# A change to a kernel

A Trainium2 kernel in raw Bass. Each change is traced through the code before it is run; then its result is given, and at the end why.

## The inputs

From the reference program:

~~~python
D_MODEL = 1024
BATCH = 1
SEQ = 512
DEPTH = 2
MEM_LEN = 256
EPS = 1e-6
N_EVEN = (DEPTH + 1) // 2
N_ODD = DEPTH // 2
HEAD_DIM = 64
SWA_Q_HEADS = (D_MODEL // 2) // HEAD_DIM
SWA_KV_HEADS = SWA_Q_HEADS // 4
WINDOW = 128
SWA_Q_COLS = SWA_Q_HEADS * HEAD_DIM
SWA_KV_COLS = SWA_KV_HEADS * HEAD_DIM
SWA_COLS = SWA_Q_COLS + 2 * SWA_KV_COLS
RWKV_HEADS = (D_MODEL // 2) // HEAD_DIM
RWKV_WIDTH = RWKV_HEADS * HEAD_DIM
RWKV_DECAY_RANK = 64
RWKV_A_RANK = 64
RWKV_GATE_RANK = 128
RWKV_COLS = 3 * RWKV_WIDTH + RWKV_DECAY_RANK + RWKV_A_RANK + RWKV_GATE_RANK
RWKV_LN_EPS = 64e-5
EVEN_IN_COLS = SWA_COLS + RWKV_COLS
EVEN_MIX_WIDTH = SWA_Q_COLS + RWKV_WIDTH
GLA_HEADS = 4
GLA_KEY_WIDTH = D_MODEL // 2
GLA_VAL_WIDTH = D_MODEL
GLA_DK = GLA_KEY_WIDTH // GLA_HEADS
GLA_DV = GLA_VAL_WIDTH // GLA_HEADS
GLA_GATE_RANK = 16
GLA_GATE_NORM = 16.0
GLA_CHUNK = 64
ODD_IN_COLS = 2 * GLA_KEY_WIDTH + 2 * GLA_VAL_WIDTH + GLA_GATE_RANK
XA_HEADS = 4
XA_HEAD_DIM = 128
~~~

The reference program's inputs, by name, type and shape:

~~~text
x: float32 [1, 512, 1024]
mem: float32 [1, 256, 1024]
norm_mix: float32 [2, 1024]
norm_xattn: float32 [2, 1024]
norm_moe: float32 [2, 1024]
norm_final: float32 [1024]
ev_w_in: float32 [1, 1024, 2560]
ev_sinks: float32 [1, 8]
ev_mu: float32 [1, 1792]
ev_w0: float32 [1, 512]
ev_w2: float32 [1, 64, 512]
ev_a0: float32 [1, 512]
ev_a2: float32 [1, 64, 512]
ev_g2: float32 [1, 128, 512]
ev_k_k: float32 [1, 512]
ev_k_a: float32 [1, 512]
ev_r_k: float32 [1, 8, 64]
ev_lnx_w: float32 [1, 512]
ev_lnx_b: float32 [1, 512]
ev_w_out: float32 [1, 1024, 1024]
od_w_in: float32 [1, 1024, 3088]
od_gate_up: float32 [1, 16, 512]
od_gate_b: float32 [1, 512]
od_onorm: float32 [1, 256]
od_w_out: float32 [1, 1024, 1024]
mem_norm: float32 [1024]
mem_wk: float32 [1024, 512]
mem_wv: float32 [1024, 512]
xa_wq: float32 [2, 1024, 512]
xa_wo: float32 [2, 512, 1024]
moe_w_group: float32 [2, 1024, 4]
moe_b_group: float32 [2, 4]
moe_w_expert: float32 [2, 1024, 32]
moe_b_expert: float32 [2, 32]
moe_w1: float32 [2, 32, 1024, 512]
moe_w3: float32 [2, 32, 1024, 512]
moe_w2: float32 [2, 32, 512, 1024]
~~~

## The kernel

This version passes the check below. Parts that the changes do not touch are left out, as marked.

~~~python
from contextlib import ExitStack
import concourse.bass as bass
from concourse import mybir
from concourse.alu_op_type import AluOpType as ALU
F32 = mybir.dt.float32
I32 = mybir.dt.int32
U32 = mybir.dt.uint32
ACT = mybir.ActivationFunctionType
AX = mybir.AxisListType
P = 128
SEQ, D, MEM = 512, 1024, 256
KD = D // P
TT = SEQ // P
MT = MEM // P
HD = 64
CH = 128
# ... lines 17 to 22 stand in the diff
GATE_NORM = 16.0
NEG = -1e30
# ... lines 25 to 40 left out
LOADS = [("ev_kvx", 0), ("ev_q", 2), ("ev_k", 1), ("ev_r", 2), ("ev_v", 0), ("ev_o0", 1), ("ev_o1", 0),
# ... lines 42 to 53 left out
SCORES_AT, TURN_AT, PV_AT, SUM_AT = (1, 6, 12, 18), (5, 11, 17, 22), (6, 12, 18, 23), (8, 11)
MEM_BANK = (0, 1, 4, 5)
SQUARES_ADDED = (1, KD, KD, KD, KD, KD)
LOGITS_AT = (3, 5, 7)
X_ORDER = (7, 1, 2, 3, 4, 5, 6, 0)
BONUS_BANK = (7, 6, 5, 7)
GATE_AT = (16, 17, 19, 20)
LORA_BANK = (2, 3, 4, 5, 6, 7, 2, 3)
SCORES = [(1, 0), (1, 1), (0, 0), (0, 1)]
TURN_BANK = (0, 2, 3, 0)
def use_of(name):
# ... lines 65 to 71 left out
class Steps:
    def __init__(self, eng, sem):
        self.eng, self.sem, self.n, self.base = eng, sem, 0, 0
    def did(self, ins):
        ins.then_inc(self.sem, 1)
        self.n += 1
    def settle(self):
        self.eng.wait_ge(self.sem, self.base + self.n)
    def then(self, ins):
        self.did(ins)
        self.settle()
# ... lines 83 to 88 left out
def halves(ap, l):
    blocks = ap.rearrange("p (b h w) -> p b h w", h=2, w=1 << l)
    return blocks[:, :, 0, :], blocks[:, :, 1, :]
def trunk(nc, a, hrows, out):
    with ExitStack() as ctx:
        KB = 1024
        cursor = [16512]
        def sb(name, shape, dt=F32, at=None):
            size = 4
            for n in shape[1:]:
                size *= n
            if at is None:
                at = cursor[0]
                cursor[0] += -(-size // 32) * 32
            return nc.alloc_sbuf_tensor_at(name, shape, dt, offset=at, align_bytes=4)
        XT = sb("XT", [P, KD, SEQ])
        HT_AT = cursor[0]
        HT = sb("HT", [P, KD, SEQ])
        RING = cursor[0]
# ... lines 108 to 110 left out
        WORK = cursor[0]
        cursor[0] += 72 * KB
        ident = sb("ident", [P, P])
        ones = sb("ones", [P, P])
        pair = sb("pair", [P, P])
        tri = sb("tri", [P, 2, P])
        level = sb("level", [P, LEVELS, P])
# ... lines 118 to 141 left out
        S3 = RING + 48 * KB
        sqT = sb("sqT", [P, 4, SEQ], at=S3)
        skT = sb("skT", [P, 5 * P], at=S3 + 8 * KB)
        sv = sb("sv", [P, 5, P], at=S3 + 8 * KB + 2560)
        smask = sb("smask", [P, 2, 2 * P], at=S3 + 14 * KB)
        sp = sb("sp", [P, 8, 2 * P], at=S3 + 16 * KB)
        spT = sb("spT", [P, 16 * P], at=S3 + 24 * KB)
        AR = sb("AR", [P, 4, 2, CH], at=S3)
        BT = sb("BT", [P, 4, CH], at=S3 + 4 * KB)
        KT = sb("KT", [P, 4, CH], at=S3 + 6 * KB)
        TOK = sb("TOK", [P, 4, 512], at=S3 + 8 * KB)
# ... lines 153 to 160 stand in the diff
        Us = sb("Us", [P, 4, 2, HD], at=HT_AT + 4 * KB)
        CS = sb("CS", [P, 4, CH], at=HT_AT + 6 * KB)
        Dp = sb("Dp", [P, 4, CH], at=WORK + 60 * KB)
        Em = sb("Em", [P, 4, CH], at=WORK + 62 * KB)
        Sn = sb("Sn", [P, 4, 2, HD], at=WORK + 64 * KB)
        Fm = sb("Fm", [P, 4, P], at=HT_AT)
        Sd = sb("Sd", [P, 4, P], at=HT_AT + 2 * KB)
        VC = sb("VC", [P, 4, CH], at=WORK + 68 * KB)
        Ep = sb("Ep", [P, 4, CH], at=WORK + 70 * KB)
        Epp = Dp
        GG = sb("GG", [P, 4, SEQ], at=RING + 40 * KB)
        KN = sb("KN", [P, 4, SEQ], at=S3 + 32 * KB)
        CS0 = sb("CS0", [P, 4, CH], at=S3 + 40 * KB)
        Dp0 = sb("Dp0", [P, 4, CH], at=S3 + 42 * KB)
        Em0 = sb("Em0", [P, 4, CH], at=WORK + 68 * KB)
        kmul = sb("kmul", [P, 2, SEQ], at=S3 + 44 * KB)
        RH = sb("RH", [P, 4, CH], at=WORK + 56 * KB)
        mid = small[:, 0, 0:4]
        pc = small[:, 1, 0:4]
        fc = small[:, 2, 0:4]
        fp = small[:, 8, 0:4]
# ... lines 182 to 250 left out
        nit, nitf = tab("nit", [P, 2], I32), tab("nitf", [P, 2])
        bei, bef = tab("bei", [P, NBLK], I32), tab("bef", [P, NBLK])
        idx = tab("idx", [P, NPAIR], I32)
# ... lines 254 to 266 left out
        ps = ctx.enter_context(nc.psum_tensor("ps", [P, 8, 512], F32))
        s = {n: ctx.enter_context(nc.semaphore(n)) for n in (
            "v_step", "a_step", "g_step",
            "ident_in", "consts", "gain_in", "par_in", "brow_in", "par_turned", "par_ready", "row_root", "row_diag", "x_turned", "lora_in",
            "xt_ready", "sq_ready", "scaled_a", "scaled_v", "og_silu", "sq_added", "sum_ready", "rstd_ready", "h_ready", "proj_done", "proj_taken", "res_done",
# ... lines 272 to 278 stand in the diff
            "hh_half", "wr_in", "mx_in", "mx_sq", "mx_added", "mx_sum", "mx_root", "mx_rs", "logit_done", "lt_in",
            "plan_v", "plan_a", "plan_p", "plan_g", "slot_hot", "rows_made", "slots_in", "h_turned", "h_taken", "h_stored",
# ... lines 281 to 288 left out
        def _(sp):
# ... lines 290 to 306 left out
            for h, name in enumerate(("ev_o0", "ev_o1")):
                w = a["ev_w_out"][0][:, 512 * h:512 * h + 512]
                dst = W8[dict(LOADS)[name]]
                sources[name] = [(dst[0:64, 0:4, :], w[0:256, :].rearrange("(j d) n -> d j n", d=HD)),
                                 (dst[64:128, 0:4, :], w[256:512, :].rearrange("(j d) n -> d j n", d=HD)),
                                 (dst[:, 4:8, :], w[512:1024, :].rearrange("(k p) n -> p k n", p=P))]
            def load(name):
                slot, _, former = use_of(name)
                if former:
                    sp.wait_ge(s[former[0]], former[1])
                for dst, src in sources[name]:
                    if len(dst.shape) == 3 and len(src.shape) == 2:
                        src = src.rearrange("(k p) n -> p k n", p=P)
                    sp.dma_start(dst, src).then_inc(w_loaded[slot], 16)
# ... lines 321 to 376 left out
            dst = out[0].rearrange("(t p) d -> t p d", p=P)
            for t in range(TT):
                sp.wait_ge(s["f_taken"], t + 1)
                sp.dma_start(dst[t], osb[:, t, :]).then_inc(s["out_stored"], 16)
            sp.wait_ge(s["out_stored"], 16 * TT)
        @block.gpsimd
        def _(pool):
# ... lines 384 to 400 left out
            for l in range(LEVELS):
                h = 1 << l
                half = level[:, l, :].rearrange("p (b h w) -> p b h w", h=2, w=h)[:, :, 1, :]
# ... lines 404 to 417 left out
            def even():
                def from_middle(c, t, CS=CS, Dp=Dp):
                    pool.wait_ge(s["ck_scan"], c + 1)
                    pool.sem_inc(s["go"], 1)
                    g.tensor_tensor(CS[:, :, :], CS[:, :, :], mid.unsqueeze(2).broadcast_to([P, 4, CH]), ALU.subtract).then_inc(s["ck_mid"], 1)
                    pool.wait_ge(s["ck_mid"], c + 1)
                    pool.sem_inc(s["go"], 1)
                    g.tensor_tensor(Dp[:, :, :], CS[:, :, :], SGt[:, :, t], ALU.subtract).then_inc(s["ck_cs"], 1)
# ... lines 426 to 429 left out
                def mask_keys(c, i):
                    q, r = SCORES[i]
                    part = MK[:, 2 * q:2 * q + 2, r, :, :].rearrange("p j x t -> p j (x t)")
# ... lines 433 to 442 stand in the diff
                for c in range(NCH):
                    t = slice((c + 1) * CH, (c + 2) * CH)
                    following = c + 1 < NCH
                    pool.wait_ge(s["ck_el"], c + 1)
                    pool.wait_ge(s["ck_y_in"], c + 1)
# ... lines 448 to 471 stand in the diff
                acc = squares[:, 0, :]
# ... lines 473 to 478 left out
            def odd():
                for c in range(NCH):
# ... lines 481 to 483 left out
                    g.tensor_tensor(yh, yh, grs[:, :, :].unsqueeze(2).broadcast_to([P, 4, 2, CH]), ALU.mult).then_inc(s["g_half"], 1)
# ... lines 485 to 531 left out
        def _(act):
# ... lines 533 to 545 left out
            for name, (c0, k) in PARAMS.items():
                if name == "norm_mix":
                    continue
                src = a[name]
                while len(src.shape) > 1:
                    src = src.rearrange({2: "a b -> (a b)", 3: "a b c -> (a b c)"}[len(src.shape)])
                act.dma_start(prow[c0:c0 + k, :], src.rearrange("(r p) -> r p", p=P)).then_inc(s["par_in"], 16)
# ... lines 553 to 560 left out
            def norm(src, squares, width):
                for k in range(KD):
                    sc.activation(squares[:, k, :], src[:, k, :], ACT.Square).then_inc(s["sq_ready"], 1)
                n["norm"] += 1
                factor(width)
            def scaled(dst, squares, weight, first, step=1):
                for k in range(KD):
                    act.wait_ge(s["xt_ready"], n["xt"] - 7 + k)
                    if k % step == 0:
                        sc.activation(dst[:, k, :], XT[:, k, :], ACT.Copy, scale=col(weight, first + k)).then_inc(s["scaled_a"], 1)
# ... lines 571 to 584 left out
            def inverse_root(dst, src, count, eps, sem=None, value=None):
# ... lines 586 to 592 left out
            def take(dst, src=None, last=True, func=ACT.Copy, **k):
                act.wait_ge(s["proj_done"], n["proj"] + 1)
                if src is None:
                    src = ps[:, n["proj"] % 2, :]
# ... lines 597 to 600 left out
            def even():
# ... lines 602 to 607 left out
                def swa_pt(b):
                    act.wait_ge(s["sm_turned"], b + 1)
                    sc.activation(spT[:, :].rearrange("p (b n) -> p b n", b=4), ps[:, 4:8, :], ACT.Copy).then_inc(s["sm_pt"], 1)
                def swa_out(b):
                    act.wait_ge(s["sm_pv"], b + 1)
                    sc.activation(SO[:, :, b * P:b * P + P], ps[:, 2, :].rearrange("p (j q) -> p j q", j=4), ACT.Copy).then_inc(s["sm_out"], 1)
# ... lines 614 to 625 left out
                def gate_tile(j):
                    act.wait_ge(s["gate_done"], j + 1)
                    sc.activation(GG[:, j, :], ps[:, 3, :], ACT.Copy).then_inc(s["gate_in"], 1)
# ... lines 629 to 631 left out
                def decays(c, CS=CS, Dp=Dp, Em=Em):
# ... lines 633 to 636 left out
                    sc.activation(pc, mid, ACT.Exp, scale=-DECAY).then_inc(s["ck_exp"], 1)
# ... lines 638 to 688 left out
                def turned(c, k):
                    act.wait_ge(s["ck_turned"], 4 * c + k + 1)
                    sc.activation(TOK[:, k, :], ps[:, TURN_BANK[k], :], ACT.Copy).then_inc(s["ck_tok"], 1)
                for c in range(NCH):
                    for k in range(4):
                        turned(c, k)
                    for i, (q, r) in enumerate(SCORES):
                        act.wait_ge(s["ck_kmat"], 4 * c + i + 1)
                        sc.activation(MK[:, 2 * q:2 * q + 2, r, :, :].rearrange("p j x t -> p j (x t)"),
# ... lines 698 to 710 stand in the diff
                    sc.activation(Us[:, :, :, :].rearrange("p j r v -> p (j r v)"), ps[:, 0, :], ACT.Copy).then_inc(s["u_in"], 1)
                    act.wait_ge(s["ck_y"], c + 1)
                    sc.activation(HT[:, 4:8, c * CH:c * CH + CH], ps[:, 3, :].rearrange("p (j t) -> p j t", j=4),
                                  ACT.Copy).then_inc(s["ck_y_in"], 1)
# ... lines 715 to 717 left out
                inverse_root(At[:, :, :], ps[:, 4:8, :], HD, 1).then_inc(s["post_a"], 1)
# ... lines 719 to 721 left out
                for q in range(4):
                    st.then(sc.activation(memT[:, 2 * q:2 * q + 2, :], ps[:, MEM_BANK[q], :].rearrange("p (k t) -> p k t", k=2), ACT.Copy))
                norm(memT, memN, MEM)
                n["xt"] += 8
            def cross(L):
# ... lines 727 to 744 left out
                def take_turned(h):
                    act.wait_ge(s["sm_turned"], off + h + 1)
                    sc.activation(xpT[h][:, :, :], ps[:, 2:4, :], ACT.Copy).then_inc(s["sm_pt"], 1)
# ... lines 748 to 760 left out
                for h in range(4):
                    act.wait_ge(s["sm_pv"], 4 + 4 * L + h + 1)
                    sc.activation(xo[:, h, :], ps[:, (n["proj"] + h) % 2, :], ACT.Copy).then_inc(s["sm_out"], 1)
                n["xt"] += 8
            def odd():
# ... lines 766 to 782 left out
                def take_keys(c):
                    act.wait_ge(s["g_turned"], c + 1)
                    sc.activation(gkt[:, :], ps[:, 7, :], ACT.Copy).then_inc(s["g_tok"], 1)
# ... lines 786 to 796 left out
                for c in range(NCH):
# ... lines 798 to 800 left out
                    sc.activation(HT[:, :, c * CH:c * CH + CH], y, ACT.Copy).then_inc(s["g_sq"], 1)
# ... lines 802 to 808 left out
            def moe(L, pairs):
                for k in range(KD):
                    act.wait_ge(s["xt_ready"], n["xt"] - 7 + k)
                    sc.activation(HT[:, k, :], XT[:, k, :], ACT.Copy, scale=col("norm_moe", 8 * L + k)).then_inc(s["mx_in"], 1)
# ... lines 813 to 816 left out
                sc.activation(LT[0:NR, :], ps[0:NR, 4, :], ACT.Copy).then_inc(s["lt_in"], 1)
# ... lines 818 to 837 left out
                def take_hidden(b, i):
                    act.wait_ge(s["hh_done"], i * 2 + (pairs * 2 + (b + L + 3)))
                    sc.activation(hs[b][:, :].rearrange("p (k q) -> p k q", k=4), ps[:, 2 + b, :].rearrange("p (q k) -> p k q", k=4), ACT.Copy).then_inc(s["hs_in"], 1)
# ... lines 841 to 876 left out
        def _(pe):
            te = nc.tensor
            n = {"proj": 0, "norm": 0, "xt": 8, "added": 0}
            def mm(o, l, r, first=True, last=True):
                return te.matmul(o, l, r, start=first, stop=last)
# ... lines 882 to 885 left out
            te.transpose(ps[:, 0, 0:16], prow[0:16, :], ident[0:16, 0:16]).then_inc(s["par_turned"], 1)
# ... lines 887 to 925 left out
            def weights(name):
                slot, loaded, _ = use_of(name)
# ... lines 928 to 942 left out
            def even():
                pe.wait_ge(s["xt_ready"], 1)
                pe.wait_ge(s["row_diag"], 1)
                mm(ps[:, 7, :], ones[:, :], rs[:, :]).then_inc(s["sum_ready"], 1)
# ... lines 947 to 949 left out
                for j in range(2):
                    o = 256 + j * P
                    for k in range(KD):
                        if j == 0:
                            normed(k)
                        if j == 1 and k == 4:
# ... lines 956 to 958 left out
                            mm(ps[:, 2, P:P + 80], ones[0:1, :], brow[0:1, :]).then_inc(s["par_turned"], 1)
# ... lines 960 to 962 left out
                def lora_tile(i):
# ... lines 964 to 969 left out
                    mm(ps[:, LORA_BANK[i], :], lora[q, 0, j * P:j * P + P], X2[q, 0, :]).then_inc(s["lora_done"], 1)
# ... lines 971 to 1020 left out
                def sum_keys(j):
# ... lines 1022 to 1026 left out
                    mm(ps[:, 3 - j % 2, :], pair[:, :], Vt[:, j, :]).then_inc(s["pre_p"], 1)
                def gate_tile(j):
                    if j:
                        pe.wait_ge(s["gate_in"], j)
                    mm(ps[:, 3, :], lora[:, 1, j * P:j * P + P], X2[:, 1, :]).then_inc(s["gate_done"], 1)
                def attend(half):
                    if half in SCORES_AT:
                        scores(SCORES_AT.index(half))
                    if half in PV_AT:
                        pv(PV_AT.index(half))
# ... lines 1037 to 1042 left out
                    if half in TURN_AT:
                        turn(TURN_AT.index(half))
                    if half in GATE_AT:
                        gate_tile(GATE_AT.index(half))
                half = 0
                for name in ("ev_k", "ev_r", "ev_v"):
                    slot = weights(name)
                    for j in range(4):
                        pe.wait_ge(s["proj_taken"], n["proj"] - 1)
                        for k in range(KD):
# ... lines 1053 to 1055 left out
                            ins = mm(bank(), W8[slot][:, k, j * P:j * P + P], HT[:, k, :], k == 0, k == KD - 1)
                        n["proj"] += 1
                        ins.then_inc(s["proj_done"], 1)
                def part(o, l, r, first):
                    return te.matmul(o, l, r, start=first, stop=False, skip_group_check=True)
                def score(lt, q, sem):
                    for j in (2 * q, 2 * q + 1):
                        for r in range(2):
                            rr = slice(64 * r, 64 * r + 64)
                            ins = mm(ps[:, 4 + 2 * q + r, 256 * (j % 2):256 * (j % 2) + 256], lt[rr, j, :],
                                     AR[rr, j, :, :].rearrange("p x t -> p (x t)"))
                            if j == 2 * q + 1:
                                ins.then_inc(s[sem], 1)
                def score_beta(c):
# ... lines 1070 to 1076 stand in the diff
                    score(KT, 1, "ck_kmat")
                    score(KT, 0, "ck_kmat")
                def turn_chunk(c, k):
                    src = (AR[:, :, 0, :], BT[:, :, :], KT[:, :, :], VC[:, :, :])[k]
                    for j in range(4):
                        ins = te.transpose(ps[:, TURN_BANK[k], j * P:j * P + P], src[:, j, :], ident[:, :])
# ... lines 1083 to 1093 left out
                pe.wait_ge(s["proj_taken"], n["proj"])
                pe.wait_ge(s["sm_out"], 4)
# ... lines 1096 to 1110 stand in the diff
                        if c == NCH - 1 and l <= 4:
                            pe.wait_ge(s["bonus_p"], l)
                            if l == 4:
                                pe.wait_ge(s["bonus_in"], 1)
# ... lines 1115 to 1121 stand in the diff
                                    h = 64 * (2 * j + r)
# ... lines 1123 to 1148 stand in the diff
                        ins = part(ps[:, 0, j * P:j * P + P], WT[:, j, :], Sn[:, j, :, :].rearrange("p r v -> p (r v)"), False)
                    ins.then_inc(s["u_done"], 1)
                    pe.wait_ge(s["ck_rh"], c + 1)
                    for j in range(4):
                        part(ps[:, 3, j * P:j * P + P], Sn[:, j, :, :].rearrange("p r v -> p (r v)"), RH[:, j, :], j == 0)
                    if c + 1 < NCH:
                        for j in range(4):
                            part(ps[:, 1, j * P:j * P + P], TOK[:, 2, j * P:j * P + P], TOK[:, 3, j * P:j * P + P], j == 0)
                    for j in range(4):
                        for r in range(2):
                            h = 64 * (2 * j + r)
                            part(ps[64 * r:64 * r + 64, 3, j * P:j * P + P], TOK[:, 3, h:h + 64], MK[:, j, r, 1, :], False)
                    pe.wait_ge(s["u_in"], c + 1)
                    for j in range(4):
                        for r in range(2):
                            ins = part(ps[64 * r:64 * r + 64, 3, j * P:j * P + P], Us[:, j, r, :], MA[c % 2][:, j, r, 1, :], False)
                    ins.then_inc(s["ck_y"], 1)
                    if c + 1 < NCH:
                        for j in range(4):
                            ins = part(ps[:, 1, j * P:j * P + P], TOK[:, 1, j * P:j * P + P], Us[:, j, :, :].rearrange("p r v -> p (r v)"), False)
# ... lines 1169 to 1171 left out
                def half_tile(mt):
# ... lines 1173 to 1176 left out
                    for k in range(4):
                        ins = mm(ps[:, 2 + mt % 2, :], W8[slots[mt // 4]][:, k, P * (mt % 4):P * (mt % 4) + P], SO[:, k, :], k == 0, k == 3)
                    ins.then_inc(s["half_done"], 1)
                def head_sums(src):
                    for j in range(4):
                        ins = mm(ps[:, 4 + j, :], pair[:, :], src(j))
# ... lines 1183 to 1196 left out
                pe.wait_ge(s["ck_y_in"], NCH + 1)
                pe.wait_ge(s["bonus_in"], 4)
# ... lines 1199 to 1293 left out
            def odd():
# ... lines 1295 to 1354 left out
                pe.wait_ge(s["g_out"], NCH // 2)
                pe.wait_ge(s["g_sq"], 2 * NCH)
# ... lines 1357 to 1362 left out
                pe.wait_ge(s["g_out"], NCH)
                pe.wait_ge(s["g_tok"], NCH - 1)
# ... lines 1365 to 1505 left out
        def _(dve):
            st = Steps(dve, s["v_step"])
            ve = nc.vector
            n = {"norm": 0, "xt": 8}
            def bcast(ap, shape):
                return ap.broadcast_to(shape)
# ... lines 1512 to 1523 left out
            def norm(src, dst, width, gain, first):
                n["norm"] += 1
                dve.wait_ge(s["rstd_ready"], n["norm"] - 1)
                for k in range(KD):
                    ve.scalar_tensor_tensor(dst[:, k, :], src[:, k, :], col(gain, first + k), rs[:, 0:width], ALU.mult, ALU.mult).then_inc(s["h_ready"], 1)
# ... lines 1529 to 1536 left out
            def take(dst, i, parts=P):
                dve.wait_ge(s["proj_done"], i + 1)
                dve.wait_ge(s["proj_taken"], i)
                ve.tensor_tensor(dst, ps[0:parts, i % 2, :], rs[0:parts, :], ALU.mult).then_inc(s["proj_taken"], 1)
            def even():
# ... lines 1542 to 1552 left out
                def begin_softmax(b):
                    dve.wait_ge(s["sm_scored"], b + 1)
                    dve.wait_ge(s["sm_turned"], b)
                    st.then(ve.scalar_tensor_tensor(sp[:, :, :], ps[:, 4:8, :].rearrange("p b (h k) -> p (b h) k", h=2), HD ** -0.5,
                                                    bcast(smask[:, min(b, 1), :].unsqueeze(1), [P, 8, 2 * P]), ALU.mult, ALU.add))
# ... lines 1558 to 1561 left out
                def end_softmax(b):
# ... lines 1563 to 1565 left out
                    ve.tensor_tensor(sp[:, :, :], sp[:, :, :], bcast(srec.unsqueeze(2), [P, 8, 2 * P]), ALU.mult).then_inc(s["sm_norm"], 1)
                tiles = [X2[:, 0, :], X2[:, 1, :]] + [t[:, j, :] for t in (Kt, Rt, Vt) for j in range(4)]
                def shift(i):
# ... lines 1569 to 1579 stand in the diff
                def bound_sum(j):
                    dve.wait_ge(s["pre_p"], j + 1)
# ... lines 1582 to 1586 left out
                cumulate(first, CS0)
# ... lines 1588 to 1621 left out
                dve.wait_ge(s["ck_exp"], 1)
                ve.tensor_tensor(AR[:, :, 1, :], Rt[:, :, first], Ep[:, :, :], ALU.mult)
                ve.tensor_tensor(AR[:, :, 0, :], KKt[:, :, first], Dp0[:, :, :], ALU.mult)
                ve.tensor_tensor(BT[:, :, :], At[:, :, first], Em0[:, :, :], ALU.mult)
# ... lines 1626 to 1656 stand in the diff
                    dve.wait_ge(s["bonus_sum"], j + 1)
                    ve.tensor_tensor(Vt[:, j, :], ps[:, BONUS_BANK[j], :], Vt[:, j, :], ALU.mult).then_inc(s["bonus_in"], 1)
                    dve.wait_ge(s["bonus_in"], j + 1)
                    ve.scalar_tensor_tensor(Vt[:, j, :], Vt[:, j, :], col("ev_lnx_b", j), GG[:, j, :], ALU.add, ALU.mult)
# ... lines 1661 to 1700 stand in the diff
                        st.then(ve.tensor_tensor(Sf, Sf, bcast(fp.unsqueeze(2), [P, 4, P]), ALU.mult))
                        dve.wait_ge(s["ck_sd"], c + 1)
# ... lines 1703 to 1708 left out
                ve.scalar_tensor_tensor(HT[:, 4:8, :], ps[:, 4:8, :], -1.0 / HD, HT[:, 4:8, :], ALU.mult, ALU.add).then_inc(s["post_v"], 1)
# ... lines 1710 to 1727 left out
            def cross(L):
# ... lines 1729 to 1738 left out
                def weigh(h):
# ... lines 1740 to 1742 left out
                    ve.tensor_tensor(xp[:, h % 2, :, :], xp[:, h % 2, :, :], bcast(srec[:, q].unsqueeze(2), [P, 4, MEM]), ALU.mult).then_inc(s["sm_norm"], 1)
# ... lines 1744 to 1756 left out
            def odd():
# ... lines 1758 to 1768 left out
                def mask(c):
                    dve.wait_ge(s["g_mat"], c + 1)
                    ve.tensor_tensor(gat[:, :, :], ps[:, 6, :].rearrange("p (h t) -> p h t", h=4),
                                     bcast(tri[:, 1, :].unsqueeze(1), [P, 4, CH]), ALU.mult).then_inc(s["g_masked"], 1)
# ... lines 1773 to 1785 left out
                ve.tensor_tensor(cs, cs, bcast(mids, [P, 4 * NCH, CH]), ALU.subtract).then_inc(s["g_cs"], 1)
# ... lines 1787 to 1804 left out
                for c in range(NCH):
                    if c:
                        mask(c)
                    if c + 1 < NCH:
                        dve.wait_ge(s["g_added"], c + 1)
                        st.then(ve.tensor_tensor(gsn[:, :, :], ps[:, 4:6, :].rearrange("p b (h v) -> p (b h) v", h=2), gsn[:, :, :], ALU.add))
                        ve.tensor_tensor(gsn[:, :, :], gsn[:, :, :], bcast(gnext[:, :, c:c + 1], [P, 4, 256]), ALU.mult).then_inc(s["g_state"], 1)
# ... lines 1812 to 1816 left out
            def moe(L, pairs):
# ... lines 1818 to 1833 left out
                ve.tensor_tensor(gex[:, :, :], groups, bcast(gm[:, :].unsqueeze(2), [P, TT, NG]), ALU.subtract).then_inc(s["plan_v"], 1)
# ... lines 1835 to 1851 left out
                ve.tensor_tensor(dv[:, :].unsqueeze(2), e8[:, :, 1:2], e8[:, :, 0:1], ALU.subtract).then_inc(s["plan_v"], 1)
# ... lines 1853 to 1858 left out
                ve.tensor_tensor(hot[:, :, :, :].rearrange("p t j c -> p (t j) c"), bcast(io[:, 0:BLK].unsqueeze(1), [P, 8, BLK]),
                                 bcast(nm[:, :, :].rearrange("p t j -> p (t j)").unsqueeze(2), [P, 8, BLK]), ALU.is_equal).then_inc(s["slot_hot"], 1)
# ... lines 1861 to 1971 left out
~~~

## The check

Each version is built for the chip and then run in the instruction-level simulator with its race detector on. The run must end, and the outputs must be finite and agree with the reference within bounds. A version can fail by a data race, a semaphore race, a deadlock, NaN or inf, wrong values, a read of memory that it has not written, or a refusal by the build. The simulator fills memory that was never written with NaN and refuses most reads of bytes that still belong to an earlier tile.

## Change 1, to the kernel above

~~~diff
--- before.py
+++ after.py
@@ -17,6 +17,8 @@
 NCH = SEQ // CH
 LEVELS = 7
 SQUARE = 5
+CORNER = 6
+IX, IV, IU = 4 * LEVELS, 4 * (LEVELS - 1), 2 * (LEVELS - 1)
 EPS = 1e-6
 GN_EPS = 64e-5
 DECAY = 0.6065306597126334
@@ -153,8 +155,7 @@
         MA = [sb(f"MA{b}", [P, 4, 2, 2, CH], at=(S3 + 16 * KB, RING + 32 * KB)[b]) for b in range(2)]
         MK = sb("MK", [P, 4, 2, 2, CH], at=S3 + 24 * KB)
         XI = [sb(f"XI{r}", [P, 4, CH], at=S3 + (32 + 8 * r) * KB) for r in range(2)]
-        XJ = [sb(f"XJ{r}", [P, 4, CH], at=S3 + (34 + 8 * r) * KB) for r in range(2)]
-        TL = [sb(f"TL{r}", [P, 4, CH], at=S3 + (36 + 8 * r) * KB) for r in range(2)]
+        XJ = [[sb(f"XJ{r}_{b}", [P, 4, CH], at=S3 + (34 + 8 * r + 2 * b) * KB) for r in range(2)] for b in range(2)]
         UL = [sb(f"UL{r}", [P, 4, CH], at=S3 + (38 + 8 * r) * KB) for r in range(2)]
         AKV = sb("AKV", [P, 512], at=HT_AT)
         WT = sb("WT", [P, 4, CH], at=HT_AT + 2 * KB)
@@ -272,7 +273,7 @@
             "sm_scored", "sm_max", "sm_exp", "sm_norm", "sm_turned", "sm_pt", "sm_pv", "sm_out",
             "shifted", "lora_done", "lora_taken", "kk_max", "pre_a", "pre_p", "post_v", "post_a", "post_p", "gate_done", "gate_in", "bonus_sum", "bonus_p", "bonus_in", "half_done", "half_in",
             "ck_scan", "ck_mid", "ck_cs", "ck_rh", "ck_sn", "ck_exp", "ck_el", "ck_vc", "ck_turned", "ck_tok", "ck_mat", "ck_masked", "ck_kmat", "ck_kraw", "ck_kmask", "ck_sd", "ck_y", "ck_y_in", "ck_s",
-            "iv_tl", "iv_tr", "iv_u", "iv_ul", "iv_v", "iv_x", "akv_done", "akv_in", "wt_done", "wt_in", "u_done", "u_in",
+            "iv_id", "iv_j", "iv_u", "iv_ul", "iv_v", "iv_x", "akv_done", "akv_in", "wt_done", "wt_in", "u_done", "u_in",
             "og_in", "g_cs", "g_exp", "g_scaled", "g_turned", "g_tok", "g_mat", "g_masked", "g_y", "g_sq", "g_sum", "g_ln", "g_rs",
             "g_added", "g_state", "g_half", "g_out",
             "mem_in", "mem_turned", "gup_in",
@@ -433,10 +434,6 @@
                     pool.wait_ge(s["ck_kraw"], 4 * c + i + 1)
                     g.tensor_tensor(part, part, tri[:, :, :].rearrange("p x t -> p (x t)").unsqueeze(1).broadcast_to([P, 2, 2 * CH]),
                                     ALU.mult).then_inc(s["ck_kmask"], 1)
-                def mask_level(c, l):
-                    pool.wait_ge(s["iv_u"], c * (2 * LEVELS - 2) + 2 * (l - 1))
-                    g.tensor_tensor(TL[1][:, :, :], MA[c % 2][:, :, 1, 0, :],
-                                    level[:, l, :].unsqueeze(1).broadcast_to([P, 4, CH]), ALU.mult).then_inc(s["iv_tr"], 1)
                 from_middle(0, slice(0, CH), CS0, Dp0)
                 pool.wait_ge(s["shifted"], 14)
                 values(0)
@@ -448,24 +445,19 @@
                     g.tensor_copy(RH[:, :, :], AR[:, :, 1, :]).then_inc(s["ck_rh"], 1)
                     mask_keys(c, 0)
                     mask_keys(c, 1)
-                    mask_level(c, 2)
                     mask_keys(c, 2)
                     mask_keys(c, 3)
-                    mask_level(c, 3)
                     if following:
                         from_middle(c + 1, t)
                         values(c + 1)
-                    mask_level(c, 4)
                     if following:
                         pool.wait_ge(s["ck_kmat"], 4 * c + 4)
                         pool.wait_ge(s["ck_rh"], c + 1)
                         pool.wait_ge(s["ck_exp"], c + 2)
                         g.tensor_tensor(AR[:, :, 1, :], Rt[:, :, t], Ep[:, :, :], ALU.mult)
-                    mask_level(c, 5)
                     if following:
                         g.tensor_tensor(AR[:, :, 0, :], KKt[:, :, t], Epp[:, :, :], ALU.mult)
                         g.tensor_tensor(BT[:, :, :], At[:, :, t], Em[:, :, :], ALU.mult)
-                    mask_level(c, 6)
                     if following:
                         g.tensor_tensor(KT[:, :, :], Kt[:, :, t], Em[:, :, :], ALU.mult).then_inc(s["ck_el"], 1)
             def add_squares(i, squares, width=SEQ):
@@ -698,13 +690,17 @@
                                       ps[:, 4 + 2 * q + r, :].rearrange("p (j n) -> p j n", j=2), ACT.Copy).then_inc(s["ck_kraw"], 1)
                     for l in range(1, LEVELS):
                         for r in range(2):
-                            act.wait_ge(s["iv_u"], c * (2 * LEVELS - 2) + (2 * l + r - 1))
+                            act.wait_ge(s["iv_u"], c * IU + (2 * l + r - 1))
                             sc.activation(UL[r][:, :, :].rearrange("p j t -> p (j t)"), ps[:, r, :], ACT.Copy).then_inc(s["iv_ul"], 1)
-                        if l == 2:
+                        if l == 3:
                             act.wait_ge(s["akv_done"], c + 1)
                             sc.activation(AKV[:, :], ps[:, 3, :], ACT.Copy).then_inc(s["akv_in"], 1)
-                        if l == 3 and c + 1 < NCH:
+                        if l == 4 and c + 1 < NCH:
                             decays(c + 1)
+                        if l == 5 and c + 1 < NCH:
+                            for r in range(2):
+                                sc.activation(XJ[(c + 1) % 2][r][:, :, :], ident[:, :].unsqueeze(1).broadcast_to([P, 4, CH]),
+                                              ACT.Copy).then_inc(s["iv_id"], 1)
                     act.wait_ge(s["wt_done"], c + 1)
                     sc.activation(WT[:, :, :].rearrange("p j t -> p (j t)"), ps[:, 2, :], ACT.Copy).then_inc(s["wt_in"], 1)
                     act.wait_ge(s["u_done"], c + 1)
@@ -1070,7 +1066,7 @@
                     pe.wait_ge(s["ck_el"], c + 1)
                     score(BT, 1, "ck_mat")
                     if c:
-                        pe.wait_ge(s["iv_x"], c * (2 * LEVELS))
+                        pe.wait_ge(s["iv_x"], c * IX)
                     score(BT, 0, "ck_mat")
                 def score_keys(c):
                     pe.wait_ge(s["ck_masked"], 4 * c + 4)
@@ -1096,15 +1092,15 @@
                 open_chunk(0)
                 for c in range(NCH):
                     pe.wait_ge(s["ck_tok"], c * 4 + 4)
+                    XN, MA_ = XJ[c % 2], MA[c % 2]
                     for l in range(1, LEVELS):
                         for r in range(2):
-                            k = 2 * (l - 1) + r
-                            pe.wait_ge(s["iv_x"], c * (2 * LEVELS) + (k + 1))
-                            pe.wait_ge(s[("iv_tl", "iv_tr")[r]], c * (LEVELS - 1) + l)
                             if c and l == 1 and r == 1:
                                 pe.wait_ge(s["ck_sd"], c)
                             for j in range(4):
-                                ins = mm(ps[:, r, j * P:j * P + P], TL[r][:, j, :], XI[r][:, j, :])
+                                if j % 2 == 0:
+                                    pe.wait_ge(s["iv_x"], c * IX + 4 * (l - 1) + 2 * r + j // 2 + 1)
+                                ins = mm(ps[:, r, j * P:j * P + P], MA_[:, j, r, 0, :], XI[r][:, j, :])
                             ins.then_inc(s["iv_u"], 1)
                         if l == 1:
                             pe.wait_ge(s["ck_kraw"], 4 * c + 4)
@@ -1115,7 +1111,7 @@
                             mm(ps[:, BONUS_BANK[l - 1], :], pair[:, :], KKt[:, l - 1, :]).then_inc(s["bonus_sum"], 1)
                         if c == NCH - 1 and l == SQUARE:
                             pe.wait_ge(s["bonus_in"], 3)
-                        if l == 2:
+                        if l == 3:
                             pe.wait_ge(s["ck_kmask"], 4 * c + 4)
                             for j in range(4):
                                 for r in range(2):
@@ -1123,26 +1119,28 @@
                                     ins = mm(ps[:, 3, h:h + 64], MK[:, j, r, 0, :], TOK[:, 3, h:h + 64])
                             ins.then_inc(s["akv_done"], 1)
                         for r in range(2):
-                            k = 2 * (l - 1) + r
-                            pe.wait_ge(s["iv_ul"], c * (2 * LEVELS - 2) + (k + 1))
+                            pe.wait_ge(s["iv_ul"], c * IU + 2 * (l - 1) + r + 1)
+                            if l == CORNER:
+                                pe.wait_ge(s["iv_j"], 4 * c + 2 * r + 2)
                             for j in range(4):
                                 if l == SQUARE:
-                                    mm(ps[:, 5 + r, j * HD:j * HD + HD], XJ[r][:, j, :], halves(UL[r][:, j, :], l)[0])
-                                ins = mm(ps[:, (2, 4)[r], j * HD:j * HD + HD], UL[r][:, j, :], halves(XJ[r][:, j, :], l)[1])
-                            ins.then_inc(s["iv_v"], 1)
+                                    mm(ps[:, 5 + r, j * 32:j * 32 + 32], XN[r][:, j, :], UL[r][:, j, 0:32])
+                                ins = mm(ps[:, (2, 4)[r], j * HD:j * HD + HD], UL[r][:, j, :], halves(XN[r][:, j, :], l)[1])
+                                if j % 2:
+                                    ins.then_inc(s["iv_v"], 1)
                     if c + 1 < NCH:
                         score_beta(c + 1)
-                    pe.wait_ge(s["iv_x"], (c + 1) * (2 * LEVELS))
+                    pe.wait_ge(s["iv_x"], (c + 1) * IX)
                     for j in range(4):
                         for r in range(2):
                             h = 64 * (2 * j + r)
-                            ins = mm(ps[64 * r:64 * r + 64, 2, j * P:j * P + P], TOK[:, 0, h:h + 64], XJ[r][:, j, :])
+                            ins = mm(ps[64 * r:64 * r + 64, 2, j * P:j * P + P], TOK[:, 0, h:h + 64], XN[r][:, j, :])
                     ins.then_inc(s["wt_done"], 1)
                     pe.wait_ge(s["akv_in"], c + 1)
                     for j in range(4):
                         for r in range(2):
                             h = 64 * (2 * j + r)
-                            part(ps[:, 0, h:h + 64], XJ[r][:, j, :], AKV[:, h:h + 64], h == 0)
+                            part(ps[:, 0, h:h + 64], XN[r][:, j, :], AKV[:, h:h + 64], h == 0)
                     pe.wait_ge(s["wt_in"], c + 1)
                     pe.wait_ge(s["ck_sn"], c + 1)
                     for j in range(4):
@@ -1569,11 +1567,12 @@
                     dst = tiles[i]
                     dve.wait_ge(s["proj_taken"], i + 1 if i < 2 else i + 7)
                     ve.tensor_tensor(dst[:, 1:SEQ], dst[:, 1:SEQ], shf[:, i % 2, 0:SEQ - 1], ALU.add).then_inc(s["shifted"], 1)
-                def cumulate(t, CS=CS):
-                    for j in range(4):
+                def cumulate(t, CS=CS, which=range(4)):
+                    for j in which:
                         ins = ve.tensor_tensor_scan(CS[:, j, :], ones[:, :], SGt[:, j, t], 0.0, ALU.mult, ALU.add)
-                    st.then(ins)
-                    ve.tensor_copy(mid.unsqueeze(2), CS[:, :, CH // 2 - 1:CH // 2]).then_inc(s["ck_scan"], 1)
+                    if j == 3:
+                        st.then(ins)
+                        ve.tensor_copy(mid.unsqueeze(2), CS[:, :, CH // 2 - 1:CH // 2]).then_inc(s["ck_scan"], 1)
                 def raw_keys(j):
                     dve.wait_ge(s["shifted"], 3 + j)
                     return ve.tensor_scalar(KKt[:, j, :], Kt[:, j, :], col("ev_k_k", j), None, ALU.mult)
@@ -1626,31 +1625,40 @@
                 ve.tensor_tensor(KT[:, :, :], Kt[:, :, first], Em0[:, :, :], ALU.mult).then_inc(s["ck_el"], 1)
                 shift(12)
                 shift(13)
-                def flat(x):
-                    return x[:, :, :].rearrange("p j t -> p (j t)")
-                def masked(dst, c, r, l):
-                    return ve.tensor_tensor(dst[:, :, :], MA[c % 2][:, :, r, 0, :], bcast(level[:, l, :].unsqueeze(1), [P, 4, CH]), ALU.mult)
+                mask = level[:, :, :].bitcast(I32)
+                def flat(x, h):
+                    return x[:, 2 * h:2 * h + 2, :].rearrange("p j t -> p (j t)")
+                def placed(dst, src, l, h):
+                    w = 1 << l
+                    out = dst[:, 2 * h:2 * h + 2, :].rearrange("p j (b h w) -> p j b h w", h=2, w=w)[:, :, :, 1, :]
+                    valid = mask[:, l, :].rearrange("p (b h w) -> p b h w", h=2, w=w)[:, :, 1, :]
+                    return ve.copy_predicated(out, bcast(valid.unsqueeze(1), [P, 2, P // (2 * w), w]),
+                                              src.rearrange("p (j b w) -> p j b w", j=2, w=w))
                 Sf = Sn[:, :, :, :].rearrange("p j r v -> p j (r v)")
                 def begin_inverse(c):
+                    for i, (q, r) in enumerate(SCORES):
+                        dve.wait_ge(s["ck_mat"], 4 * c + i + 1)
+                        ve.tensor_tensor(MA[c % 2][:, 2 * q:2 * q + 2, r, :, :].rearrange("p j x t -> p j (x t)"),
+                                         ps[:, 4 + 2 * q + r, :].rearrange("p (j n) -> p j n", j=2),
+                                         bcast(tri[:, :, :].rearrange("p x t -> p (x t)").unsqueeze(1), [P, 2, 2 * CH]),
+                                         ALU.mult).then_inc(s["ck_masked"], 1)
+                    dve.wait_ge(s["ck_masked"], 4 * c + 4)
+                    if c:
+                        dve.wait_ge(s["iv_id"], 2 * c)
+                    else:
+                        for r in range(2):
+                            st.did(ve.tensor_copy(XJ[0][r][:, :, :], bcast(ident[:, :].unsqueeze(1), [P, 4, CH])))
+                        st.settle()
                     for r in range(2):
-                        for q in (1, 0):
-                            dve.wait_ge(s["ck_mat"], 4 * c + SCORES.index((q, r)) + 1)
-                            ve.tensor_tensor(MA[c % 2][:, 2 * q:2 * q + 2, r, :, :].rearrange("p j x t -> p j (x t)"),
-                                             ps[:, 4 + 2 * q + r, :].rearrange("p (j n) -> p j n", j=2),
-                                             bcast(tri[:, :, :].rearrange("p x t -> p (x t)").unsqueeze(1), [P, 2, 2 * CH]),
-                                             ALU.mult).then_inc(s["ck_masked"], 1)
-                        dve.wait_ge(s["ck_masked"], 4 * c + 2 * r + 2)
-                        if c:
-                            dve.wait_ge(s["u_done"], c)
-                        st.then(masked(XJ[r], c, r, 0))
-                        st.then(ve.tensor_tensor(XJ[r][:, :, :], XJ[r][:, :, :], bcast(ident[:, :].unsqueeze(1), [P, 4, CH]), ALU.add))
-                        ve.transpose(flat(XI[r]), flat(XJ[r])).then_inc(s["iv_x"], 1)
-                        masked(TL[r], c, r, 1).then_inc(s[("iv_tl", "iv_tr")[r]], 1)
-                        if c and r == 0:
-                            dve.wait_ge(s["ck_exp"], c + 1)
-                            st.then(ve.tensor_tensor(fp, fc, pc, ALU.mult))
-                            st.then(ve.tensor_tensor(Fm[:, :, :], bcast(pair[:, :].unsqueeze(1), [P, 4, P]),
-                                                     bcast(fp.unsqueeze(2), [P, 4, P]), ALU.mult))
+                        st.then(ve.copy_predicated(XJ[c % 2][r][:, :, :], bcast(mask[:, 0, :].unsqueeze(1), [P, 4, CH]), MA[c % 2][:, :, r, 0, :]))
+                        for h in range(2):
+                            ve.transpose(flat(XI[r], h), flat(XJ[c % 2][r], h)).then_inc(s["iv_x"], 1)
+                def state_factor(c):
+                    dve.wait_ge(s["ck_exp"], c + 1)
+                    dve.wait_ge(s["u_done"], c)
+                    st.then(ve.tensor_tensor(fp, fc, pc, ALU.mult))
+                    st.then(ve.tensor_tensor(Fm[:, :, :], bcast(pair[:, :].unsqueeze(1), [P, 4, P]),
+                                             bcast(fp.unsqueeze(2), [P, 4, P]), ALU.mult))
                 def weighted_keys(j):
                     ve.scalar_tensor_tensor(KKt[:, j, :], Rt[:, j, :], col("ev_r_k", j), Kt[:, j, :], ALU.mult, ALU.mult).then_inc(s["bonus_p"], 1)
                 def bonus(j):
@@ -1661,40 +1669,40 @@
                 begin_inverse(0)
                 for c in range(NCH):
                     following = slice((c + 1) * CH, (c + 2) * CH)
-                    dve.wait_ge(s["ck_exp"], c + 1)
-                    st.then(ve.tensor_copy(fc.unsqueeze(2), Ep[:, :, CH - 1:CH]))
                     if c + 1 == NCH:
                         dve.wait_ge(s["ck_el"], NCH)
                         dve.wait_ge(s["ck_vc"], NCH)
                         weighted_keys(0)
                         weighted_keys(1)
                     for l in range(1, LEVELS):
-                        k = 2 * (l - 1)
+                        for r in range(2):
+                            for h in range(2):
+                                dve.wait_ge(s["iv_v"], c * IV + 4 * (l - 1) + 2 * r + h + 1)
+                                got = ps[:, (2, 4)[r], 128 * h:128 * h + 128]
+                                if l == CORNER:
+                                    ve.tensor_copy(XJ[c % 2][r][0:64, 2 * h:2 * h + 2, 64:128],
+                                                   ps[0:64, (2, 4)[r], 128 * h:128 * h + 128].rearrange("p (j w) -> p j w", j=2)).then_inc(s["iv_x"], 1)
+                                elif l == SQUARE:
+                                    ve.tensor_copy(XI[r][32:64, 2 * h:2 * h + 2, 0:32],
+                                                   ps[32:64, 5 + r, 64 * h:64 * h + 64].rearrange("p (j w) -> p j w", j=2)).then_inc(s["iv_x"], 1)
+                                    placed(XJ[c % 2][r], got, l, h).then_inc(s["iv_j"], 1)
+                                else:
+                                    st.then(placed(XJ[c % 2][r], got, l, h))
+                                    ve.transpose(flat(XI[r], h), flat(XJ[c % 2][r], h)).then_inc(s["iv_x"], 1)
+                        if l == 1 and c + 1 < NCH:
+                            dve.wait_ge(s["ck_exp"], c + 1)
+                            st.then(ve.tensor_copy(fc.unsqueeze(2), Ep[:, :, CH - 1:CH]))
+                            cumulate(following, which=(0, 1))
                         if l == 2 and c + 1 < NCH:
-                            cumulate(following)
+                            cumulate(following, which=(2, 3))
                         if l == 1 and c + 1 == NCH:
                             weighted_keys(2)
                             weighted_keys(3)
                         if 2 <= l <= 5 and c + 1 == NCH:
                             bonus(l - 2)
-                        if l + 1 < LEVELS:
-                            dve.wait_ge(s["iv_u"], c * (2 * LEVELS - 2) + (k + 1))
-                            masked(TL[0], c, 0, l + 1).then_inc(s["iv_tl"], 1)
-                        for r in range(2):
-                            dve.wait_ge(s["iv_v"], c * (2 * LEVELS - 2) + (k + r + 1))
-                            dve.wait_ge(s["iv_x"], c * (2 * LEVELS) + (k + r + 1))
-                            w = 1 << l
-                            if l == SQUARE:
-                                o = halves(flat(XI[r]), l)[0]
-                                st.then(ve.tensor_tensor(o, ps[:, 5 + r, 0:256].rearrange("p (b w) -> p b w", w=w), o, ALU.add))
-                            o = halves(flat(XJ[r]), l)[1]
-                            ins = ve.tensor_tensor(o, ps[:, (2, 4)[r], 0:256].rearrange("p (b w) -> p b w", w=w), o, ALU.add)
-                            if l < SQUARE:
-                                st.then(ins)
-                                ins = ve.transpose(flat(XI[r]), flat(XJ[r]))
-                            ins.then_inc(s["iv_x"], 1)
                     if c + 1 < NCH:
                         begin_inverse(c + 1)
+                        state_factor(c + 1)
                         dve.wait_ge(s["ck_s"], c + 1)
                         ve.tensor_tensor(Sd[:, :, :], ps[:, 1, :].rearrange("p (j n) -> p j n", j=4), Fm[:, :, :], ALU.mult).then_inc(s["ck_sd"], 1)
                         dve.wait_ge(s["ck_sn"], c + 1)
~~~

### Trace

1. Hunks in order.
 - Constants: CORNER=6, IX=28, IV=24, IU=12.
 - Buffers: TL is dropped and XJ becomes XJ[b][r], at S3+34/36 KB for r=0 and 42/44 KB for r=1.
 - Semaphores: iv_tl and iv_tr give way to iv_id and iv_j.
 - Pool: all mask_level calls go.
 - ACT: the AKV copy moves to l=3 and decays to l=4; identities are written at l=5.
 - PE: U takes raw MA, XI waits come per half, iv_v fires after j=1 and j=3, and the l=5 square shrinks to 32 columns per j.
 - DVE: cumulate is split, begin_inverse is rewritten, `placed` uses copy_predicated, and state_factor is separate.

2. Does the algebra hold without masked TL? U = MA^T·XI and V = UL^T·XJ give X·MA·X. X is block diagonal before level l, so the block beside each diagonal pair is exactly the wanted product. `placed` copies only where `mask[:, l, :]` is nonzero, and XJ held zero there from the identity. This assumes level's nonzero entries are +1; the lines that fill level are left out. For l=6 only X's upper-left 64 columns matter on the left. The missing XI block is rows 32:64, columns 0:32, and the new square writes `XI[r][32:64, 2 * h:2 * h + 2, 0:32]`. The value is XN^T·U[:, 0:32], the transpose of the new corner.

3. Shapes of `placed` at l=1: out is [P,2,32,2], valid is broadcast to [P,2,32,2], and src 128 splits as j=2, b=32, w=2. At l=5 they are [P,2,1,32] for out and valid, and 128 gives j=2, b=2, w=32. Does 2 disagree with 1? P//(2w) at w=32 is 128//64=2, and out has b=128/64=2, so the 1 was a slip and all three are [P,2,2,32]. The data has one PSUM input and the mask is an SBUF integer view. CORNER moves partitions 0:64 to 0:64 and the square moves 32:64 to 32:64, so no operand changes partitions.

4. iv_x counts: begin gives 4 and six levels give 4 each, so 28=IX. PE at l=1, r=0, j=0 waits 28c+1. At l=3, r=1, j=2 it waits 28c+12. At l=6, r=1, j=2 it waits 28c+24, the last square copy. iv_v gives 4 per level, 24=IV; DVE's last wait in chunk 0 is 20+2+1+1=24. iv_j gives 4 per chunk, and PE at CORNER waits 4c+2r+2. For r=0 that is the two halves of r=0. Each semaphore has one incrementing engine, so no other increment can satisfy a wait early.

5. XJ reuse: ACT writes XJ[(c+1)%2] at l=5 of chunk c. Its last PE readers are the WT and AKV products of chunk c-1, before u_done, which ACT waited for in its tail. DVE waits `s["iv_id"], 2 * c` before using it. At c=0 DVE builds XJ[0] itself and settles. The 36 and 44 KB slots are the old TL places, inside KN and kmul; ACT's write at l=5 follows several iv_u waits, far after the preparation.

6. Are Pool's removed iv_u waits missed? Pool rewrites AR, BT and KT after ck_kmat and `s["ck_exp"], c + 2`. That ck_exp increment follows ACT's UL copies up to l=4, so PE has passed chunk c's transposes. from_middle waits for ck_scan, raised by DVE after its level-2 iv_v waits. The order therefore survives through another engine.

7. Could decays stall? DVE raises ck_scan after l=2, Pool answers after mask_keys, ACT reaches decays after UL(4), and PE waits at UL(5). AKV: PE issues it at l=3 between U and V, and ACT takes it after UL(3). Neither chain returns to itself. In the last chunk bonus(0..2) run at DVE l=2..4, and PE wants bonus_in 1 at l=4 and 3 at l=5; DVE reaches both from V of l-1 or earlier.

8. fc is copied at DVE l=1, before cumulate's second part raises ck_scan, hence before ACT overwrites Ep. Fm shares HT_AT with AKV; state_factor(c+1) waits `s["u_done"], c` with its argument, so count c+1, after the AKV reads. The next AKV write follows PE's ck_sd wait. cumulate leaves j=3 only on its second call, so mid is copied once, after all four scans.

9. Now V's half signals. PE at l=1, r=0 issues j=0 to bank 2 columns 0:64 and j=1 to 64:128, then `if j % 2: ins.then_inc(s["iv_v"], 1)`. It continues with j=2 and j=3 to bank 2 columns 128:256 with no wait between. DVE waits `c * IV + 4 * (l - 1) + 2 * r + h + 1`, which is 1 for h=0. It then runs `placed`, reading `ps[:, 2, 0:128]` on all 128 partitions. Is there an edge from matmul j=2 or j=3 to that read? iv_v=1 fires on j=1. The next count, 2, is waited for only by h=1. No line makes PE wait for the h=0 read before j=2.

10. The bytes are disjoint, columns 0:128 against 128:256. That does not settle it: the Trainium skill's PSUM page says a TensorE write and a VectorE access in one bank and 32-partition quadrant collide even at disjoint columns, that the hardware does not arbitrate, and that guarding must go by bank × quadrant. Both accesses cover every quadrant of bank 2. The removed code raised iv_v once, after j=3, so the read followed the whole bank's writes.

11. The pattern repeats for bank 4 (r=1) at every level. At l=5 it includes bank 5+r: the read of `ps[32:64, 5 + r, 0:64]` after j=1 faces square products j=2,3 in that bank, where quadrant 32:64 is shared. Could the timing hide it? After j=1 completes, two short matmuls remain at l=1 and four at l=5, while DVE starts on the semaphore. Overlap is possible, and nothing orders the pair in any case.

12. Other reuse of these banks closes: V(l+1) follows U(l+1)'s iv_x waits, plus iv_j at l=6. score_beta's banks 6/7 follow the square reads, and banks 4/5 follow iv_x 28(c+1). WT in bank 2 follows the same wait.

13. Weighing: algebra, counts, slots and progress hold on the printed lines. The one fault is the half-bank read beside PE writes in the same bank, first met at chunk 0, l=1, r=0, h=0. What remains uncertain is whether the detector works by bank or by byte. The check's data-race class counts PSUM bank conflicts, so the forecast is a bank conflict between PE's j=2,3 products and DVE's first-half read.

Verdict before the run: it fails with a data race (chance of passing: 36 in 100).

### Result

The version failed with a data race.

~~~text
PsumBankConflict: PSUM bank conflict (core 0): DVE READ(ps) and the earlier PE WRITE(ps) both use PSUM bank 2, partitions 0-31, and nothing orders them: the earlier instruction is PE instruction #440 and engine DVE is only synchronized with PE instructions through #438.
Prior Instruction I-2775 :  PE Matmult out=[dt.float32@ps_set+1216:[[4096, 128], [1, 64]]] in=[dt.float32@XJ0_0_97_set+386:[[512, 128], [4, 32], [1, 2]], dt.float32@UL0_101_set+384:[[512, 128], [1, 128]]] start_tensor_calc=True stop_tensor_calc=True tile_size=(128, 128) tile_position=(0, 0)  update:S[iv_v]++1
Current Instruction I-5887 : DVE CopyPredicated wait:S[iv_v]>=1 out=[dt.float32@XJ0_0_97_set+2:[[512, 128], [4, 64], [1, 2]]] in=[dt.int32@level_61_set+130:[[896, 128], [0, 2], [4, 32], [1, 2]], dt.float32@ps_set+1024:[[4096, 128], [1, 128]]]  update:S[v_step]++1
~~~

## Trying a fix

Step 9 found it: PE #438 is `j=1`, #440 is `j=3` at `ps` offset 1216, bank 2 column 192. Both halves must wait for the later count. Changing DVE's wait also covers banks 4, 5 and 6; other banks are busy.

~~~diff
--- before.py
+++ after.py
@@ -1678,5 +1678,5 @@
                         for r in range(2):
                             for h in range(2):
-                                dve.wait_ge(s["iv_v"], c * IV + 4 * (l - 1) + 2 * r + h + 1)
+                                dve.wait_ge(s["iv_v"], c * IV + 4 * (l - 1) + 2 * r + 2)
                                 got = ps[:, (2, 4)[r], 128 * h:128 * h + 128]
                                 if l == CORNER:
~~~

Count 2r+2 of a level fires on `j=3`, after every V and square product of that r, so both halves are read with the bank complete. The total stays 24 per chunk, PE needs nothing from DVE between `j=1` and `j=3`, and later writes already wait for `iv_x` or `iv_j`. The remaining risk is a fault hidden behind the first, in the identity buffers or the left-out mask values. Chance of passing: 77 in 100.

The patched version passed the check.

The run confirms that the count after `j=3` closes the bank conflict, on a simulator and not on a chip. It cures the fault and gives up the overlap of DVE's first-half read with PE's `j=2` and `j=3`; PE's per-half `iv_x` waits remain. "Both halves must wait" and "other banks are busy" go too far. Within the level loop banks 5 and 6 hold squares only at `l == SQUARE`, and bonus sums only in the last chunk. Separate banks could also serve if each half's square stood beside its V and the other uses of those banks, the bonus sums and the scores of `score_beta`, were moved or made to wait.

## Why change 1 failed

The rule is the one on the Trainium skill's PSUM page: a TensorE write and a VectorE access need an ordering by bank × quadrant, whatever the columns. Before the change one `iv_v` per r, raised after the last product, gave it to every read.

A run on a chip could go wrong too: the page measures such pairs colliding even at disjoint columns, with no arbitration. This kernel was not run on one.

The trace in hindsight. Step 9 decided it, finding that iv_v=1 covers only j=0 and j=1; step 10 supplied the bank × quadrant rule. The counts of step 4 hold: 28 and 24 per chunk, and waits of 12 and 24 past 28c on iv_x. Step 3 first writes "[P,2,1,32]"; the value is 128//64=2, so [P,2,2,32], which the step itself corrects.

Step 13's doubt is settled for this pair: between PE and DVE in PSUM the detector works by bank and partitions, not bytes. Step 11's second place, the square reads in banks 5 and 6, is unordered in the failing version too; the message does not name it, and the patched version orders it by the same wait. Step 2 rested on left-out lines for the values of `level`; the passing run fits its assumption.

To carry over. When a change signals a group of matmuls part-way so that VectorE or ScalarE can begin on the first half, check which PSUM bank and quadrants the remaining matmuls write; disjoint columns in a shared quadrant of one bank still need an ordering, or a move to another bank or quadrant.
